# A change to a kernel

A Trainium2 kernel in raw Bass. Each change is traced through the code before it is run; then its result is given, and at the end why.

## The inputs

From the reference program:

~~~python
D_MODEL = 1024
BATCH = 1
SEQ = 512
DEPTH = 1
N_HEADS = 16
HEAD_DIM = 64
N_KV = 4
GROUP = N_HEADS // N_KV
ROPE_DIM = HEAD_DIM // 4
ROPE_THETA = 500000.0
CMP_BLOCK = 32
CMP_STRIDE = 16
CMP_HIDDEN = 4 * HEAD_DIM
SEL_BLOCK = 64
SEL_TOPK = 16
WINDOW = 512
Q_BLOCK = 128
CONV_DIM = D_MODEL
CONV_WIDTH = 31
D_FF = ((8 * D_MODEL // 3 + 255) // 256) * 256
EPS = 1e-6
SPLIT_SIZES = [N_HEADS * HEAD_DIM] + [N_KV * HEAD_DIM] * 6 + [3 * N_HEADS, CONV_DIM, CONV_DIM, D_MODEL, D_MODEL]
IN_COLS = sum(SPLIT_SIZES)
_first_inputs = first_inputs
_narrow_inputs = first_inputs
POOL_WINDOWS = (2, 4, 8, 16)
N_POOL_GROUPS = 4
POOL_WIDTH = D_MODEL // 2
POOL_GROUP = POOL_WIDTH // N_POOL_GROUPS
POOL_OUT_GROUP = D_MODEL // N_POOL_GROUPS
DN_HEADS = 8
DN_HEAD_DIM = 128
DN_WIDTH = DN_HEADS * DN_HEAD_DIM
CONV_K = 4
CHUNK = 64
D_FF_2 = 4 * D_MODEL
PLE_DIM = 256
LN_EPS = 1e-5
RMS_EPS = 1e-6
L2_EPS = 1e-6
DEEPNORM_ALPHA = (2.0 * DEPTH) ** 0.25
QKV_WIDTH = 3 * DN_WIDTH
def setup_inputs(seed=0):
    out = dict(first_inputs(seed))
    for name, value in second_inputs(seed + 1).items():
        if name != "x":
            out[name + "_2"] = value
    for name, value in third_inputs(seed + 2).items():
        if name != "x":
            out[name + "_3"] = value
    return out
def setup_inputs(seed=0):
    import zlib
    import numpy as np
    out = dict(_drawn_inputs(seed))
    spreads = {}
    factors = {'g_mix_3': 2.69, 'g_pe_3': 19.821, 'sinks_3': 4.763, 'rel_bias_3': 4.497}
    for name, (base, spread) in spreads.items():
        noise = np.random.default_rng([zlib.crc32(name.encode()), seed]).standard_normal(out[name].shape)
        drawn = base * np.exp(spread * noise) if base else spread * noise
        out[name] = __import__('jax').numpy.asarray(drawn.astype(out[name].dtype))
    for name, factor in factors.items():
        out[name] = (out[name] * factor).astype(out[name].dtype)
    return out
~~~

## The kernel

This version passes the check below. Parts that the changes do not touch are left out, as marked.

~~~python
import math
from contextlib import ExitStack
import numpy as np
import concourse.bass as bass
from concourse import mybir
F32 = mybir.dt.float32
F32R = mybir.dt.float32r
I32 = mybir.dt.int32
ALU = mybir.AluOpType
ACT = mybir.ActivationFunctionType
AX = mybir.AxisListType
P = 128
# ... lines 13 to 15 left out
TT = S // P
# ... lines 17 to 19 left out
ROPED = [12, 13, 10, 11, 8, 9, 0, 1, 2, 3, 4, 5, 6, 7]
SWAPS = ((2, 3, 4), (5, 6, 7), (8, 9), (10, 11), (12, 13))
NCMP = 31
DFF1 = 2816
NSLICE1 = DFF1 // P
NEG = -1.0e30
PLANS = {
    1: [("conv_gate", 16), ("qk", 16), ("token_major", 5), ("compress", 8), ("attn_gate", 8), ("conv_merge_gate", 8), ("conv_out", 8),
        ("attn_out", 8),
        ("ffn_up_0", 16), ("ffn_down_0", 8), ("ffn_up_1", 16), ("ffn_down_1", 8), ("ffn_up_2", 12), ("ffn_down_2", 8)],
    2: [("pool_in", 4), ("beta_a", 1), ("qkv", 24), ("pool_w", 1), ("z_gate_b", 16), ("gate_a_2", 8), ("w_out_2", 8)]
       + [(f"{n}_{q}_2", 8) for q in range(4) for n in ("up", "down")] + [("ple_2", 10)],
    3: [("qk_3", 12), ("kb_3", 1), ("v_3", 5), ("gate_a_3", 8), ("gate_b_3", 8), ("up_3", 8), ("w_o_3", 8)]
       + [(f"{n}_{q}_3", 8) for q in range(4) for n in ("up", "down")] + [("ple_3", 10)],
}
def plan(blocks):
    first, count, n = {}, {}, 0
    for b in blocks:
        for name, k in PLANS[b]:
            first[name], count[name] = n, k
            n += k
    return first, count, n, n + 2 - n % 2
def places(*named):
    at, n = {}, 0
    for name, k in named:
        at[name] = n
        n += k
    return at, n
COLS = {
    1: places(("g_mix", 8), ("conv_w", 8 * TAPS), ("conv_b", 8), ("conv_ng", 8), ("conv_nb", 8), ("b_conv_out", 8),
              ("g_ffn", 8), ("g_final", 8), ("cmp_pos", 32)),
    2: places(("ln_in_g", 8), ("ln_in_b", 8), ("pool_scale", 8), ("conv_w", 96), ("a_log", 8), ("dt_bias", 8), ("o_norm", 1),
              ("ln1_g", 8), ("ln1_b", 8), ("ln2_g", 8), ("ln2_b", 8)),
    3: places(("g_mix", 8), ("g_mlp", 8), ("g_pe", 8), ("g_final", 8), ("sinks", 8)),
}
# ... lines 55 to 61 stand in the diff
SHARED = 2 * P
N_COLS = max(n for _, n in COLS.values())
N_CONSTS = max(n for _, n in CONSTS.values())
def constants():
    c = np.zeros((3, P, N_CONSTS), np.float32)
    def put(block, name, a):
        a = np.asarray(a, np.float32).reshape(P, -1)
        at = CONSTS[block][0][name]
        c[block - 1, :, at:at + a.shape[1]] = a
    p = np.arange(P)
    k, m = p[:, None], p[None, :]
    for b in (1, 2, 3):
        put(b, "ident", np.eye(P))
        put(b, "ones", np.ones((P, P)))
    put(1, "swap", ((m % DH < 8) & (k == m + 8)) | ((m % DH >= 8) & (m % DH < 16) & (k == m - 8)))
    put(1, "causal", np.where(m <= k, 0.0, NEG))
    tok = np.arange(S).reshape(TT, P).T
    ends = np.arange(NCMP) * 16 + 31
    put(1, "cmp_mask", np.where(ends[None, None, :] <= tok[:, :, None], 0.0, NEG))
    put(1, "cmp_valid", tok >= 31)
    d = p % DH
    put(1, "freq", np.where(d < 16, np.float32(500000.0) ** (-(d % 8).astype(np.float32) * 2 / 16), 0.0))
    put(1, "rope_s", np.where(d < 8, -1.0, np.where(d < 16, 1.0, 0.0)))
    put(1, "half_pi", np.full(P, np.pi / 2))
# ... lines 86 to 92 stand in the diff
    put(3, "strict", k < m)
    put(3, "mask_t", np.where(k < m, 0.0, NEG))
    put(3, "minus_sum", np.where(k >= m, -1.0, 0.0))
    put(3, "minus_ones", -np.ones((P, P)))
    put(3, "turn", k + m == P - 1)
    return c
def build(nc, t, out, blocks=(1, 2, 3)):
    ctx = ExitStack()
    FIRST, COUNT, LAST, n_units = plan(blocks)
    with ctx:
        def sb(name, shape, dt=F32):
            return ctx.enter_context(nc.sbuf_tensor(name, shape, dt))
        def sem(name):
            return ctx.enter_context(nc.semaphore(name))
        psum = ctx.enter_context(nc.psum_tensor("bank", [P, 8 * 512], F32))
        bank = [psum[:, 512 * i:512 * i + 512] for i in range(8)]
        raw = sb("raw", [P, 2, 1024])
        w_hi = sb("w_hi", [P, 2, KT, P], F32R)
        w_lo = sb("w_lo", [P, 2, KT, P], F32R)
        X = sb("X", [P, KT, S])
# ... lines 113 to 119 stand in the diff
        big = sb("big", [P, BIG])
        cols = sb("cols", [P, N_COLS])
        cst = sb("cst", [P, N_CONSTS])
        tmp = sb("tmp", [P, 4, S])
        stat = sb("stat", [P, 2, S])
        HI, LO = (act[:, 0, 0], act[:, 1, 0]), (act[:, 0, 1], act[:, 1, 1])
        A, B = 0, 1
        def col(block, name, i=0, n=1):
            return cols[:, bass.ds(COLS[block][0][name] + i, n)]
        def const(block, name, n=1, i=0):
            at = CONSTS[block][0][name] + i
            return cst[:, at:at + n]
        ident, ones = const(1, "ident", 128), const(1, "ones", 128)
        IDENT_R, CAUSAL_R, CMP_MASK_R = mask_r[:, 0:P], mask_r[:, P:2 * P], mask_r[:, 2 * P:MASKS]
        def keys_padded(branch, parity, g):
            return act[:, 1, branch, 4 * parity + g].bitcast(F32)
        def score_tile(n):
            kw = (n % 4 + 1) * P
            step = kw if kw <= 256 else 512
            return psum[:, 1024 + 1024 * (n % 2):][:, 0:2 * step].rearrange("p (j k) -> p j k", j=2)[:, :, 0:kw]
        at = [MASKS]
        def region(n):
            a = at[0]
            at[0] += n
            assert at[0] <= BIG, at[0]
            return big[:, a:a + n]
        ZW = S + TAPS - 1
        Z = region(KT * ZW).rearrange("p (c t) -> p c t", t=ZW)
        Z_OUT = Z[:, :, TAPS - 1:]
        QK = region(16 * S).rearrange("p (c t) -> p c t", t=S)
        V_TOK = region(5 * TT * P).rearrange("p (u t f) -> p u t f", u=5, t=TT)
        GA = X
        SCR = region(4 * S)
        COS, SIN = SCR[:, 0:S], SCR[:, S:2 * S]
        CONV_GATE = QK[:, 0:8]
        PT = SCR.rearrange("p (b a t) -> p b a t", b=2, a=2)
        PC = region(TT * P).rearrange("p (q n) -> p q n", q=TT)
        PCT = region(2 * S).rearrange("p (b n) -> p b n", b=2)
        KC_PADDED = region(2 * NKV * NCMP).rearrange("p (b n) -> p b n", b=2)
        VC_T = region(NKV * DH)
        O_TOK = region(2 * S).rearrange("p (b q n) -> p b q n", b=2, q=TT)
        CW2K = region(2 * P).rearrange("p (c d) -> p c d", c=2)
        CW2V = region(2 * DH).rearrange("p (c d) -> p c d", c=2)
        CST = region(4)
        CMP_FACTOR = region(8).rearrange("p (b q) -> p b q", b=2)
        MX = region(16).rearrange("p (b k) -> p b k", b=2)
        SUMS = region(8).rearrange("p (b k) -> p b k", b=4)
        FACTOR = region(2)
        HID = stat.rearrange("p a t -> p (a t)")[:, 0:4 * 124].rearrange("p (m c n) -> p m c n", m=2, c=2)
        at[0] = 0
        PAD = 3
        QKV = region(24 * (S + PAD)).rearrange("p (c t) -> p c t", t=S + PAD)
# ... lines 172 to 179 stand in the diff
        BA = region(TT * 16).rearrange("p (q c) -> p q c", q=TT)
        at[0] = after_heads
        YA = region(KT * S).rearrange("p (c t) -> p c t", t=S)
        tile4 = lambda: region(S).rearrange("p (q n) -> p q n", q=TT)
        MT, TM = tile4(), tile4()
        UM, ATT, KG = ([tile4(), tile4()] for _ in range(3))
        VNEW, RHS, ST = region(P), region(P), region(P)
        XM, EG = stat[:, 0].rearrange("p (q n) -> p q n", q=TT), stat[:, 1]
        VB = tmp[:, 2:4].rearrange("p b (q n) -> p b q n", q=TT)
        spare = act_f[:, 2 * KT * S:].rearrange("p (b c t) -> p b c t", b=2, t=S)[:, :, 4:8]
        RB, QG = spare[:, :, 0:3], spare[:, :, 3]
        ROWS = RB[:, 1]
        head_rows = nc.dram_tensor("head_rows", (8, 3, S), F32, kind="Internal").ap() if 2 in blocks else None
        at[0] = 0
        QKB = region(13 * S).rearrange("p (c t) -> p c t", t=S)
        KBD = region(2 * S).rearrange("p (g t) -> p g t", t=S)
        V3 = region(5 * TT * P).rearrange("p (u t f) -> p u t f", u=5, t=TT)
        GATE_B = QKB[:, 0:KT]
        BIAS = region(8 * 256).rearrange("p (h n) -> p h n", h=8)
        LS = region(8 * S).rearrange("p (b a t) -> p b a t", b=2, a=TT)
        BIAS_T = LS[:, 1].rearrange("p a t -> p (a t)").rearrange("p (h n) -> p h n", h=8)
        GATE_A = LS.rearrange("p b a t -> p (b a) t")
        SC = region(TT * 256).rearrange("p (n k) -> p n k", n=TT)
        P3 = SC.rearrange("p n k -> p (n k)").rearrange("p (a t) -> p a t", a=2)
        PB = region(TT * 256).rearrange("p (n k) -> p n k", n=TT)
        PTB = region(TT * 256).rearrange("p (n k) -> p n k", n=TT)
        SW = region(24).rearrange("p (x n) -> p x n", x=6)
        REL, HOT, BROW = SC[:, 0, 0:8], PB.rearrange("p n k -> p (n k)")[:, 0:384], PTB.rearrange("p n k -> p (n k)")[:, 0:384]
        bias_rows = nc.dram_tensor("bias_rows", (8, 384), F32, kind="Internal").ap() if 3 in blocks else None
        params_in, consts_in = sem("params_in"), sem("consts_in")
        x_in = sem("x_in")
        w_loaded = [sem("w_loaded_even"), sem("w_loaded_odd")]
        w_hi_ready, w_lo_ready = sem("w_hi_ready"), sem("w_lo_ready")
        mm_done = sem("mm_done")
# ... lines 214 to 218 left out
        dve_step, act_step = sem("dve_step"), sem("act_step")
# ... lines 220 to 244 left out
        beta_made, sp_in, sp_log, dec_ready, gc_sum, gc_kept, rows_made, rows_tr, rows_kept, decays, rows_out = (
            sem(n) for n in ("beta_made", "sp_in", "sp_log", "dec_ready", "gc_sum", "gc_kept", "rows_made", "rows_tr", "rows_kept",
                             "decays", "rows_out"))
        rows_in = [sem("rows_in_even"), sem("rows_in_odd")]
        eg_sum, eg_done, rb_step, rb_masked, dt_done, tok_done, tokv_done, kk_done, att_ready, qg_ready = (
            sem(n) for n in ("eg_sum", "eg_done", "rb_step", "rb_masked", "dt_done", "tok_done", "tokv_done", "kk_done", "att_ready",
                             "qg_ready"))
        u_ready, t_ready, x_done, x_kept, y_done, tt_done, t_kept = (
            sem(n) for n in ("u_ready", "t_ready", "x_done", "x_kept", "y_done", "tt_done", "t_kept"))
        ks_done, r_ready, v_done, vnew_ready, ds_done, s_ready, o_done, o_sq, o_sum, o_rstd, o_kept = (
            sem(n) for n in ("ks_done", "r_ready", "v_done", "vnew_ready", "ds_done", "s_ready", "o_done", "o_sq", "o_sum", "o_rstd",
                             "o_kept"))
        class Count(dict):
            def __missing__(self, k):
                return 0
            def add(self, k, n=1):
                self[k] = self[k] + n
                return self[k]
        block = ctx.enter_context(nc.Block())
        @block.sync
        def _(sp):
            for u in range(2):
                sp.dma_start(raw[:, u], t["w"][u]).then_inc(w_loaded[u], 16)
            with sp.Fori(1, n_units // 2) as i:
                for u in range(2):
                    sp.wait_ge(w_hi_ready, 2 * i + u - 1)
                    sp.wait_ge(w_lo_ready, 2 * i + u - 1)
                    sp.dma_start(raw[:, u], t["w"][2 * i + u]).then_inc(w_loaded[u], 16)
        @block.gpsimd
        def _(pool):
            if 1 in blocks:
                pool.memset(Z[:, :, 0:TAPS - 1], 0.0).then_inc(pad_cleared, 1)
            def low_half(U, u):
                pool.wait_ge(w_hi_ready, U + 1)
                pool.tensor_tensor(w_lo[:, u], raw[:, u].rearrange("p (k n) -> p k n", k=KT),
                                   w_hi[:, u].bitcast(F32), ALU.subtract).then_inc(w_lo_ready, 1)
            def low_halves(a, b):
                with pool.Fori(a // 2, b // 2) as i:
                    for u in range(2):
                        low_half(2 * i + u, u)
            def decay_arguments(h):
                rows = RB[:, h % 2].rearrange("p x (q n) -> p x q n", q=TT)
                d = rows[:, 2]
# ... lines 288 to 294 stand in the diff
                pool.wait_ge(rb_step, 3 * h + 2)
                pool.tensor_tensor(d, d, LC[:, :, h:h + 1].to_broadcast([P, TT, P]), ALU.add).then_inc(rb_step, 1)
                pool.wait_ge(rb_step, 3 * h + 3)
                pool.tensor_tensor(RB[:, h % 2, 0:2], RB[:, h % 2, 0:2], RB[:, h % 2, 2:3].to_broadcast([P, 2, S]),
                                   ALU.add).then_inc(rb_masked, 1)
            if 2 not in blocks:
                low_halves(0, n_units)
            else:
                heads, end = FIRST["pool_w"], FIRST["pool_w"] + 18
                assert heads % 2 == 0
                low_halves(0, heads)
                low_half(heads, 0)
                decay_arguments(0)
                low_half(heads + 1, 1)
                decay_arguments(1)
                for h in range(1, 9):
                    low_half(heads + 2 * h, 0)
                    if h + 1 < 8:
                        decay_arguments(h + 1)
                    low_half(heads + 2 * h + 1, 1)
                low_halves(end, n_units)
        @block.scalar
        def _(a):
            c = Count()
            def link(ins):
                ins.then_inc(act_step, 1)
                a.wait_ge(act_step, c.add("step"))
            def load_params(b):
                a.dma_start(cols[:], t["cols"][b - 1]).then_inc(params_in, 16)
                a.dma_start(cst[:], t["consts"][b - 1]).then_inc(params_in, 16)
            def load_consts(b):
                if b in blocks:
                    a.dma_start(cst[:, SHARED:], t["consts"][b - 1][:, SHARED:]).then_inc(consts_in, 16)
            def load_cols(b):
                if b != blocks[0]:
# ... lines 330 to 434 left out
            def block_1():
# ... lines 436 to 443 left out
                a.activation(COS, COS, ACT.Sin, bias=const(1, "half_pi"), scale=-1.0).then_inc(rope_table, 1)
# ... lines 445 to 579 left out
            def block_2():
# ... lines 581 to 591 left out
                a.activation(BETA, BA[:, :, 0:8], ACT.Sigmoid).then_inc(beta_made, 1)
                tables(LOG_EXP)
                a.wait_ge(sp_in, 2)
                link(a.activation(SPA, SPS, ACT.Abs))
                link(a.activation(SPU, SPA, ACT.Exp, scale=-1.0))
                link(a.activation(EXA[:, 0], col(2, "a_log", 0, 8), ACT.Exp))
                link(a.activation(LNB, LNB, ACT.Ln))
                a.activation(SPL, SPU, ACT.Ln, bias=1.0).then_inc(sp_log, 1)
                def silu(k):
                    a.wait_ge(conv4_done, k + 1)
                    a.activation(QKV_T[:, k], QKV_T[:, k], ACT.Silu).then_inc(silu_done, 1)
                    if k < 16:
                        a.wait_ge(silu_done, k + 1)
                        if k >= 2:
                            a.wait_ge(l2_sum, k - 1)
                        a.activation(tmp[:, 2 + k % 2], QKV_T[:, k], ACT.Square).then_inc(l2_sq, 1)
                LAG = 5
                tables(SILU)
                for k in range(24):
                    U = FIRST["qkv"] + k
                    split_hi(U + 1, (U + 1) % 2)
                    a.wait_ge(mm_done, U + 1)
                    a.copy(QKV_T[:, k], bank[U % 2][:]).then_inc(act_read, 1)
                    if k >= LAG:
                        silu(k - LAG)
                    if k == 22:
                        tables(LOG_EXP)
                        a.wait_ge(l2_sum, 16)
                        a.activation(HT[:, 5:7].rearrange("p x q h -> p (x q h)"), bank[5][:, 0:64], ACT.Ln,
                                     bias=const(2, "eps")).then_inc(lr_done, 1)
                        a.wait_ge(rows_made, 2)
                        a.activation(BE, BE, ACT.Exp)
                        a.activation(EGLAST, GL, ACT.Exp)
                        a.activation(EGLC, EGLC, ACT.Exp).then_inc(decays, 1)
                        tables(SILU)
                c.add("read", 4 + 24)
                a.wait_ge(rows_kept, 3)
                a.dma_start(head_rows, ROWS[0:8]).then_inc(rows_out, 16)
                for k in range(24 - LAG, 24):
                    silu(k)
                tables(LOG_EXP)
                a.wait_ge(rows_out, 16)
                def load_rows(h):
                    if h >= 2:
# ... lines 636 to 642 stand in the diff
                    to = RB[:, h % 2, 0:2].rearrange("p x t -> p (x t)")
                    a.activation(to, to, ACT.Exp).then_inc(dt_done, 1)
                def by_token(h):
                    a.wait_ge(tok_done, 2 * h + 1)
                    if h >= 2:
                        a.wait_ge(o_done, h - 1)
                    for q in range(TT):
                        ins = a.activation(KG[h % 2][:, q], bank[2][:, q * P:q * P + P], ACT.Copy, scale=EGLC[:, q, h:h + 1])
                    ins.then_inc(tokv_done, 1)
                    a.wait_ge(tok_done, 2 * h + 2)
                    for q in range(TT):
                        ins = a.activation(VB[:, h % 2, q], bank[3][:, q * P:q * P + P], ACT.Copy, scale=BETA[:, q, h:h + 1])
                    ins.then_inc(tokv_done, 1)
                def new_values(g, n):
                    a.wait_ge(v_done, 4 * g + n + 1)
                    a.copy(VNEW, bank[6][:, P:2 * P]).then_inc(vnew_ready, 1)
                def turned(h):
                    for half in range(2):
                        a.wait_ge(tt_done, 2 * h + half + 1)
                        a.copy(TM[:, 2 * half:2 * half + 2].rearrange("p q n -> p (q n)"), bank[2 + half][:, 0:256]).then_inc(t_kept, 1)
                def pool_out(j):
                    U = FIRST["pool_w"]
                    a.wait_ge(pooled_mm, j + 1) if j < KT - 1 else a.wait_ge(mm_done, U + 1)
                    a.activation(YA[:, j], bank[j % 2][:], ACT.Copy, scale=col(2, "pool_scale", j)).then_inc(pool_scaled, 1)
                def keep_unit(g, n):
                    a.wait_ge(mm_done, FIRST["z_gate_b"] + 2 * g + n + 1)
                    if n == 0:
                        a.wait_ge(qg_ready, g + 1)
                    a.copy(Z_GATE[:, g] if n == 0 else GATE_B2[:, g], bank[1][:]).then_inc(act_read, 1)
                def o_factor(g):
                    a.wait_ge(o_done, g + 1)
                    if g:
                        a.wait_ge(o_kept, g)
                    a.activation(tmp[:, 0], bank[0][:], ACT.Square).then_inc(o_sq, 1)
                def o_root(g):
                    a.wait_ge(o_sum, g + 1)
                    link(a.activation(tmp[:, 1], bank[7][:], ACT.Ln, scale=1.0 / P, bias=const(2, "eps")))
# ... lines 680 to 864 left out
        def _(v):
            c = Count()
            def link(ins):
                ins.then_inc(dve_step, 1)
                v.wait_ge(dve_step, c.add("step"))
# ... lines 870 to 897 left out
            def split(n, make, dst):
                full, made = c["full"], c["made"]
                for k in range(n + 1):
# ... lines 901 to 904 left out
                    if k >= 1:
# ... lines 906 to 909 left out
                        v.tensor_tensor(LO[dst][:, j], tmp[:, j % 2], HI[dst][:, j].bitcast(F32), ALU.subtract)\
# ... lines 911 to 955 left out
            def gated_operands(name, dst):
# ... lines 957 to 959 left out
                with v.Fori(0, n) as i:
# ... lines 961 to 969 left out
                    v.tensor_tensor(lo, tmp[:, 3], hi.bitcast(F32), ALU.subtract).then_inc(lo_made, 1)
# ... lines 971 to 973 left out
            def block_1():
# ... lines 975 to 980 left out
                link(v.tensor_scalar(ang, ang, const(1, "freq"), None, ALU.mult))
# ... lines 982 to 985 left out
                parts.append(2 * np.pi - sum(parts))
# ... lines 987 to 1023 left out
                link(v.tensor_scalar(SIN, SIN, const(1, "rope_s"), None, ALU.mult))
                def blocks_with_positions(m):
                    full = tmp[:, 2:4].rearrange("p a t -> p (a t)")[:, 0:8 * 124]
                    v.wait_ge(pair_keys_in, 16 * 16)
                    for half in range(2):
# ... lines 1029 to 1038 left out
                        v.tensor_tensor(lo, full, hi.bitcast(F32), ALU.subtract).then_inc(blocks_made, 1)
# ... lines 1040 to 1051 left out
                for q in range(TT):
                    link(v.tensor_scalar(V_TOK[:, 4, q, 0:NH], V_TOK[:, 4, q, 0:NH], const(1, "cmp_valid", 1, q), None, ALU.mult))
                for dst, name, width in ((IDENT_R, "ident", P), (CAUSAL_R, "causal", P), (CMP_MASK_R, "cmp_mask", TT * NCMP)):
                    v.tensor_copy(dst, const(1, name, width)).then_inc(masks_made, 1)
# ... lines 1056 to 1077 left out
                def per_row(x):
                    return x.unsqueeze(2).to_broadcast([P, TT, NCMP])
                def compressed_shift(h):
# ... lines 1081 to 1085 left out
                    v.tensor_tensor(PC[:, :, 0:NCMP], sc, per_row(CST), ALU.subtract).then_inc(c_shifted, 1)
# ... lines 1087 to 1133 left out
                with v.Fori(0, 4) as i:
                    for u in range(2):
# ... lines 1136 to 1148 left out
                        v.tensor_tensor(lo, z, hi.bitcast(F32), ALU.subtract).then_inc(lo_made, 1)
# ... lines 1150 to 1175 left out
            def to_operand(src, dst, k):
                v.tensor_copy(HI[dst][:, k], src).then_inc(hi_made, 1)
                v.wait_ge(hi_made, c.add("made"))
                v.tensor_tensor(LO[dst][:, k], src, HI[dst][:, k].bitcast(F32), ALU.subtract).then_inc(lo_made, 1)
            def squared_relu(name, dst):
# ... lines 1181 to 1183 left out
                with v.Fori(0, 4) as i:
                    for u in range(2):
# ... lines 1186 to 1197 left out
                        v.tensor_tensor(lo, stat[:, u], hi.bitcast(F32), ALU.subtract).then_inc(lo_made, 1)
# ... lines 1199 to 1202 left out
            def block_2():
                next_block(2)
                v.memset(QKV[:, :, 0:PAD], 0.0).then_inc(dve_step, 1)
                v.memset(U_POOL[:, :, 0:16], 0.0).then_inc(dve_step, 1)
                v.memset(WIN[:, :, 0:16], 0.0).then_inc(gated_2, 1)
                v.wait_ge(dve_step, c.add("step", 2))
# ... lines 1209 to 1213 left out
                for g in range(4):
# ... lines 1215 to 1221 left out
                    link(v.tensor_tensor(src[:, 16:32], src[:, 16:32], const(2, "per_count", 16), ALU.mult) if w == 16 else
                         v.tensor_tensor(src[:, 16:16 + w], src[:, 16:16 + w], const(2, "per_count", w), ALU.mult))
                    link(v.tensor_scalar(src[:, 16 + w:], src[:, 16 + w:], 1.0 / w, None, ALU.mult))
                    link(v.tensor_tensor(WIN[:, 0, 16:], src[:, 16:], U_POOL[:, g, 16:], ALU.subtract))
                    to_operand(WIN[:, 0, 16:], B, g)
                    v.wait_ge(lo_made, c["made"])
                v.wait_ge(tok_kept, 6 if 1 in blocks else 1)
                v.wait_ge(beta_made, 1)
                v.tensor_tensor(SPS, BA[:, :, 8:16], col(2, "dt_bias", 0, 8).unsqueeze(1).to_broadcast([P, TT, 8]),
                                ALU.add).then_inc(sp_in, 1)
                v.tensor_scalar(LNB, BETA, 1e-30, None, ALU.max).then_inc(sp_in, 1)
                v.wait_ge(sp_log, 1)
                link(v.tensor_scalar(SPW, SPU, 1.0, None, ALU.add))
                link(v.tensor_scalar(SPW, SPW, -1.0, 1e-30, ALU.add, ALU.max))
                link(v.reciprocal(SPW, SPW))
                link(v.tensor_tensor(SPW, SPW, SPU, ALU.mult))
                link(v.tensor_tensor(SPL, SPL, SPW, ALU.mult))
                link(v.tensor_scalar(SPW, SPU, -0.5, 1.0, ALU.mult, ALU.add))
                link(v.tensor_tensor(SPW, SPW, SPU, ALU.mult))
                link(v.tensor_tensor(SPL, SPL, SPW, ALU.max))
                link(v.scalar_tensor_tensor(SPL, SPS, 0.0, SPL, ALU.max, ALU.add))
                v.scalar_tensor_tensor(DEC, SPL, -1.0, EXA[:, 0:1].to_broadcast([P, TT, 8]), ALU.mult, ALU.mult)\
                 .then_inc(dec_ready, 1)
                def conv4(i):
                    v.wait_ge(act_read, reads + 5 + 2 * i + 2)
                    for j in range(4):
                        for b in range(2):
                            k = 2 * i + b
                            src = QKV[:, k, j:j + S]
                            w = col(2, "conv_w", 4 * k + j)
                            if j:
                                v.wait_ge(conv4_tap, 6 * i + 2 * j + b - 1)
                            if j == 0:
                                v.tensor_scalar(tmp[:, b], src, w, None, ALU.mult).then_inc(conv4_tap, 1)
                            elif j < 3:
                                v.scalar_tensor_tensor(tmp[:, b], src, w, tmp[:, b], ALU.mult, ALU.add).then_inc(conv4_tap, 1)
                            else:
                                v.scalar_tensor_tensor(src, src, w, tmp[:, b], ALU.mult, ALU.add).then_inc(conv4_done, 1)
                    v.wait_ge(conv4_done, 2 * i + 2)
                for i in range(12):
# ... lines 1262 to 1276 stand in the diff
                        v.wait_ge(rows_tr, 1)
                        v.tensor_copy(ROWS[0:8, 0], bank[2][0:8, :]).then_inc(rows_kept, 1)
                        v.tensor_copy(ROWS[0:8, 1], bank[3][0:8, :]).then_inc(rows_kept, 1)
                        v.tensor_copy(ROWS[0:8, 2], bank[6][0:8, :]).then_inc(rows_kept, 1)
                c.add("act_read", 29)
                v.wait_ge(decays, 1)
                link(v.tensor_scalar(BE, BE, -1.0, None, ALU.mult))
                def level(i, n=2):
                    return const(2, "levels", 128, 128 * i).unsqueeze(1).to_broadcast([P, n, P])
                def quads(x):
                    return x.rearrange("p (q n) -> p q n", q=TT)
                identities = ident.unsqueeze(1).to_broadcast([P, 2, P])
                def turn(h, half):
                    p = slice(2 * half, 2 * half + 2)
                    v.transpose(TM[:, p].rearrange("p q n -> p (q n)"), UM[h % 2][:, p].rearrange("p q n -> p (q n)"))\
                     .then_inc(t_ready, 1)
                def first_level(h, half):
                    p = slice(2 * half, 2 * half + 2)
                    v.wait_ge(kk_done, 2 * h + 1)
                    v.wait_ge(dt_done, h + 1)
                    link(v.tensor_tensor(MT[:, p], quads(bank[4])[:, p], quads(RB[:, h % 2, 0])[:, p], ALU.mult))
                    link(v.tensor_tensor(XM[:, p], MT[:, p], level(0), ALU.mult))
                    if h >= 2:
                        v.wait_ge(o_done, h - 1)
                    v.tensor_tensor(UM[h % 2][:, p], identities, XM[:, p], ALU.subtract).then_inc(u_ready, 1)
                    v.wait_ge(u_ready, 14 * h + half + 1)
                    turn(h, half)
                def scores_decayed(h):
                    b = h % 2
                    v.wait_ge(kk_done, 2 * h + 2)
                    v.tensor_tensor(ATT[b], quads(bank[5]), quads(RB[:, b, 1]), ALU.mult).then_inc(att_ready, 1)
                    v.wait_ge(eg_done, h + 1)
                    v.tensor_tensor(QG[:, b], QKV_T[:, h], EG, ALU.mult).then_inc(qg_ready, 1)
                def masked(h, l):
# ... lines 1311 to 1314 left out
                def wider(h, l):
                    for half in range(2):
                        p = slice(2 * half, 2 * half + 2)
                        v.wait_ge(y_done, 12 * h + 2 * (l - 1) + half + 1)
                        v.tensor_tensor(UM[h % 2][:, p], UM[h % 2][:, p], quads(bank[4 + half])[:, 0:2],
                                        ALU.subtract).then_inc(u_ready, 1)
# ... lines 1321 to 1323 left out
                def residual(g, n):
                    v.wait_ge(ks_done, 3 * g + n)
                    v.wait_ge(tokv_done, 2 * g + 2)
                    v.scalar_tensor_tensor(RHS, bank[6][:, 0:P], BE[:, n, g:g + 1], VB[:, g % 2, n], ALU.mult, ALU.add)\
                     .then_inc(r_ready, 1)
                def new_state(g, n):
# ... lines 1330 to 1332 left out
                    else:
                        v.wait_ge(s_ready, 3 * g + n)
                        v.scalar_tensor_tensor(ST, ST, EGLAST[:, n, g:g + 1], bank[7][:, 0:P], ALU.mult, ALU.add)\
# ... lines 1336 to 1372 left out
                with v.Fori(0, 4) as i:
                    for u in range(2):
# ... lines 1375 to 1389 left out
                        v.tensor_tensor(lo, o, hi.bitcast(F32), ALU.subtract).then_inc(lo_made, 1)
# ... lines 1391 to 1427 left out
            def block_3():
# ... lines 1429 to 1438 left out
                def softplus(m):
# ... lines 1440 to 1445 left out
                    v.tensor_tensor(LS[:, h % 2, st, 0:P], LS[:, h % 2, st, 0:P], const(3, "strict", 128), ALU.mult)\
# ... lines 1447 to 1456 left out
                def window_scores(h):
# ... lines 1458 to 1461 left out
                    link(v.tensor_tensor(SC[:, 2:4], bank[3].rearrange("p (n k) -> p n k", n=2),
                                         BIAS[:, h:h + 1].to_broadcast([P, 2, 256]), ALU.add))
# ... lines 1464 to 1493 left out
                with v.Fori(0, 4) as i:
                    for u in range(2):
# ... lines 1496 to 1509 left out
                        v.tensor_tensor(lo, tmp[:, u], hi.bitcast(F32), ALU.subtract).then_inc(lo_made, 1)
# ... lines 1511 to 1527 left out
        def _(pe):
# ... lines 1529 to 1533 left out
            def sum_squares():
                pe.wait_ge(sq_added, c.add("sq_added", KT - 1))
                pe.matmul(bank[7][:], ones, stat[:, 1], start=True, stop=True).then_inc(sq_summed, 1)
            def mean():
                pe.wait_ge(x_summed, c.add("x_summed", KT - 1))
                pe.matmul(bank[6][:], ones, stat[:, 0], start=True, stop=True).then_inc(mean_ready, 1)
# ... lines 1540 to 1577 left out
            def token_major(name, n, between=lambda k: None):
                tok = c["tok"]
                for k in range(n + 1):
# ... lines 1581 to 1585 left out
                    if k >= 1:
# ... lines 1587 to 1589 left out
                        for q in range(TT):
                            ins = pe.transpose(bank[6 + (k - 1) % 2][:, q * P:q * P + P], stat[:, (k - 1) % 2, q * P:q * P + P], ident)
# ... lines 1592 to 1594 left out
            def block_1():
# ... lines 1596 to 1600 left out
                def swap(k):
                    if k >= 2:
                        pe.wait_ge(roped, k - 1)
                    pe.matmul(bank[2 + k % 2][:], const(1, "swap", 128), QK[:, ROPED[k]], start=True, stop=True).then_inc(swapped, 1)
# ... lines 1605 to 1670 left out
                def transposes(n):
# ... lines 1672 to 1675 left out
                    if qt == 0:
                        pe.wait_ge(c_exp, h + 1)
                        for q in range(TT):
                            to = bank[0][:, P + q * P:2 * P + q * P] if q < 3 else bank[6][:, P:2 * P]
                            pe.transpose(to, PC[:, q], ident)
                    if qt == 1:
                        pe.wait_ge(c_kept, h + 1)
                    for j in range(2):
                        for k in range(qt + 1):
                            ins = pe.transpose(bank[6 * j][:, k * P:k * P + P], tmp[:, 2 * b + j, k * P:k * P + P], ident)
# ... lines 1686 to 1700 left out
                def turn_heads(hp):
                    pe.wait_ge(combined, 8 * hp + 8)
                    for q in range(TT):
                        ins = pe.transpose(bank[3][:, q * P:q * P + P], O_TOK[:, hp % 2, q], ident)
# ... lines 1705 to 1754 left out
                    c.add("made", KT)
                made(2)
                abase, dbase = c["act_read"], c["dve_read"]
                banks_free()
                for n in range(COUNT[f"ple_{b}"]):
                    U = FIRST[f"ple_{b}"] + n
                    s, k = U % 2, n - 1 - n // 5
                    if n % 5 == 0:
                        pe.wait_ge(w_lo_ready, U + 1)
                        if n:
                            pe.wait_ge(dve_read, dbase + 4)
                        for j in range(KT):
                            ins = three(bank[2 + j // 2][:], w_hi[:, s, j], w_lo[:, s, j], HI[B][:, j % 2], LO[B][:, j % 2],
                                        j % 2 == 0, j % 2 == 1)
                        ins.then_inc(mm_done, 1)
                        continue
                    pe.wait_ge(act_read, abase + (k if k == 4 else max(k - 1, 0)))
                    unit(U, s, A)
                c.add("act_read", 8)
                c.add("dve_read", 8)
                c.add("added", 8)
            def block_2():
                next_block(2)
                mean()
                sum_squares()
                single("pool_in", act_read, A, fresh=True)
                token_major("beta_a", 1)
                def length_squares(k):
                    pe.wait_ge(l2_sq, k + 1)
                    for q in range(TT):
                        at = k // 8 * 32 + q * 8 + k % 8
                        ins = pe.matmul(bank[5][:, at:at + 1], tmp[:, 2 + k % 2, q * P:q * P + P], ones[:, 0:1], start=True, stop=True)
                    ins.then_inc(l2_sum, 1)
                def log_decays():
# ... lines 1789 to 1795 stand in the diff
                    pe.wait_ge(act_read, base + max(k - 1, 0))
                    unit(first + k, (first + k) % 2, A)
                    if 6 <= k < 22:
                        length_squares(k - 6)
                    if k == 7:
                        log_decays()
                c.add("act_read", 24)
                pe.wait_ge(rows_made, 2)
                for q in range(TT):
                    pe.transpose(bank[2][0:8, q * P:q * P + P], S1[:, q], ident)
                    pe.transpose(bank[3][0:8, q * P:q * P + P], S2[:, q], ident)
                    ins = pe.transpose(bank[6][0:8, q * P:q * P + P], GC[:, q], ident)
                ins.then_inc(rows_tr, 1)
                U = FIRST["pool_w"]
                pe.wait_ge(w_lo_ready, U + 1)
                made(4)
                banks_free()
                def pool_unit(j):
                    if j >= 2:
                        pe.wait_ge(pool_scaled, j - 1)
                    ins = three(bank[j % 2][:], w_hi[:, U % 2, j], w_lo[:, U % 2, j], HI[B][:, j // 2], LO[B][:, j // 2], True, True)
                    ins.then_inc(pooled_mm if j < KT - 1 else mm_done, 1)
                quad = [slice(p * P, p * P + P) for p in range(TT)]
                def tokens_and_scores(h):
                    q, k, val = QKV_T[:, h], QKV_T[:, 8 + h], QKV_T[:, 16 + h]
                    if h == 0:
                        pe.wait_ge(rows_kept, 3)
                        pe.wait_ge(silu_done, 24)
                    for p in range(TT):
                        ins = pe.transpose(bank[2][:, quad[p]], k[:, quad[p]], ident)
                    ins.then_inc(tok_done, 1)
                    for p in range(TT):
                        ins = pe.transpose(bank[3][:, quad[p]], val[:, quad[p]], ident)
                    ins.then_inc(tok_done, 1)
                    pe.wait_ge(u_ready, 14 * h)
# ... lines 1831 to 1857 left out
                def level_turn(h):
                    for half in range(2):
                        pe.wait_ge(u_ready, 14 * h + 11 + half)
                        for j in range(2):
                            ins = pe.transpose(bank[2 + half][:, quad[j]], UM[h % 2][:, 2 * half + j], ident)
# ... lines 1863 to 1898 left out
                for h in range(9):
# ... lines 1900 to 1935 left out
                    if h >= 1:
                        pe.wait_ge(o_sq, h)
                        pe.wait_ge(s_ready, 3 * g + 3)
                        pe.matmul(bank[7][:], ones, tmp[:, 0], start=True, stop=True).then_inc(o_sum, 1)
# ... lines 1940 to 1951 left out
            def block_3():
# ... lines 1953 to 1960 left out
                for k in range(4):
                    pe.matmul(bank[2 + k][:], const(3, "turn", 128), BIAS_T[:, 2 * k:2 * k + 2], start=True, stop=True)\
# ... lines 1963 to 1976 left out
                def suffix(m):
# ... lines 1978 to 1980 left out
                    pe.matmul(o[:, 0:P], ident, const(3, "mask_t", 128), start=False, stop=False, skip_group_check=True)
                    ins = pe.matmul(o[:, 0:w], const(3, "minus_sum", 128), LS[:, h % 2, st, 0:w], start=False, stop=st == 3,
                                    skip_group_check=True)
                    for later in range(st + 1, TT):
                        ins = pe.matmul(o[:, (later - st) * P:w], const(3, "minus_ones", 128), LS[:, h % 2, later, 0:S - P * later],
# ... lines 1986 to 2016 left out
                def window_transposes(h):
# ... lines 2018 to 2020 left out
                    for n in range(TT):
                        for j in range(1 if n == 0 else 0, 2):
                            at = (n % 2) * 256 + j * P
                            ins = pe.transpose(bank[4 + n // 2][:, at:at + P], PB[:, n, j * P:j * P + P], ident)
# ... lines 2025 to 2123 left out
def columns(z):
    c = np.zeros((3, P, N_COLS), np.float32)
    def put(block, name, a, i=0):
        at = COLS[block][0][name] + i
        c[block - 1, :, at:at + a.shape[1]] = a
    for name, key in (("g_mix", "norm_mix_g"), ("conv_b", "conv_b"), ("conv_ng", "conv_norm_g"), ("conv_nb", "conv_norm_b"),
                      ("b_conv_out", "b_conv_out"), ("g_ffn", "norm_ffn_g"), ("g_final", "norm_final_g")):
        put(1, name, vec(z[key]))
    put(1, "conv_w", z["conv_w"].reshape(TAPS, KT, P).transpose(2, 1, 0).reshape(P, KT * TAPS))
    put(1, "cmp_pos", z["cmp_k_pos"].reshape(16, P).T)
    put(1, "cmp_pos", z["cmp_v_pos"].reshape(16, P).T, 16)
    for name in ("ln_in_g", "ln_in_b", "pool_scale", "ln1_g", "ln1_b", "ln2_g", "ln2_b"):
        put(2, name, vec(z[name + "_2"]))
    put(2, "conv_w", z["conv_w_2"].reshape(4, 24, P).transpose(2, 1, 0).reshape(P, 96))
    put(2, "a_log", np.broadcast_to(z["a_log_2"].reshape(1, 8), (P, 8)))
    put(2, "dt_bias", np.broadcast_to(z["dt_bias_2"].reshape(1, 8), (P, 8)))
    put(2, "o_norm", vec(z["o_norm_w_2"]))
    for name in ("g_mix", "g_mlp", "g_pe", "g_final"):
        put(3, name, vec(z[name + "_3"]))
    put(3, "sinks", np.broadcast_to(z["sinks_3"].reshape(1, 8), (P, 8)))
    return c
def arrays_of(z, blocks=(1, 2, 3)):
    w2 = z["cmp_k_w2"].reshape(2, P, DH).transpose(1, 0, 2)
    parts = [u for b in blocks for u in {1: stream_1, 2: stream_2, 3: stream_3}[b](z)]
    n = plan(blocks)[3] - sum(len(u) for u in parts)
# ... lines 2149 to 2180 left out
~~~

## The check

Each version is built for the chip and then run in the instruction-level simulator with its race detector on. The run must end, and the outputs must be finite and agree with the reference within bounds. A version can fail by a data race, a semaphore race, a deadlock, NaN or inf, wrong values, a read of memory that it has not written, or a refusal by the build. The simulator fills memory that was never written with NaN and refuses most reads of bytes that still belong to an earlier tile.

## Change 1, to the kernel above

~~~diff
--- before.py
+++ after.py
@@ -55,7 +55,7 @@
 CONSTS = {
     1: places(("ident", 128), ("ones", 128), ("swap", 128), ("causal", 128), ("cmp_mask", 4 * NCMP), ("cmp_valid", 4),
               ("freq", 1), ("rope_s", 1), ("half_pi", 1)),
-    2: places(("ident", 128), ("ones", 128), ("levels", 7 * 128), ("sum", 128), ("mask", 128),
+    2: places(("ident", 128), ("ones", 128), ("levels", 7 * 128), ("sum", 128), ("half", 128), ("mask", 128),
               ("per_count", 16), ("eps", 1)),
     3: places(("ident", 128), ("ones", 128), ("strict", 128), ("mask_t", 128), ("minus_sum", 128), ("minus_ones", 128), ("turn", 128)),
 }
@@ -86,7 +86,8 @@
     first = (m % 2 == 1) & (k == m - 1)
     levels = [first] + [(k // w % 2 == 1) & (m // w == k // w - 1) for w in (2, 4, 8, 16, 32, 64)]
     put(2, "levels", np.stack(levels, 1))
-    put(2, "sum", k <= m)
+    put(2, "sum", 1.0 * (k <= m) - (k < 64))
+    put(2, "half", k < 64)
     put(2, "mask", np.where(k <= m, 0.0, NEG))
     put(2, "per_count", np.broadcast_to(1.0 / np.arange(1, 17), (P, 16)))
     put(2, "eps", np.full(P, 1e-6))
@@ -113,7 +114,7 @@
         with nc.sbuf_tensor("act_f", [P, 4 * KT * S], F32) as act_f:
             pass
         act = sb("act", [P, 2, 2, KT, S], F32R)
-        BIG = 21744
+        BIG = 21616
         MASKS = 2 * P + TT * NCMP
         with nc.sbuf_tensor("mask_r", [P, MASKS], F32R) as mask_r:
             pass
@@ -172,8 +173,8 @@
         QKV_T = QKV[:, :, PAD:]
         OUT2 = QKV_T[:, 16:24]
         Z_GATE, GATE_B2 = QKV_T[:, 0:8], QKV_T[:, 8:16]
-        HT = region(19 * TT * 8).rearrange("p (x q h) -> p x q h", x=19, q=TT)
-        BETA, DEC, GC, GL, LNB, LRQ, LRK, LC, S1, S2, BE, EGLC, EGLAST, SPS, SPA, SPU, SPL, SPW, EXA = (HT[:, i] for i in range(19))
+        HT = region(20 * TT * 8).rearrange("p (x q h) -> p x q h", x=20, q=TT)
+        BETA, DEC, GC, GL, LNB, LRQ, LRK, LC, S1, S2, GH, BE, EGLC, EGLAST, SPS, SPA, SPU, SPL, SPW, EXA = (HT[:, i] for i in range(20))
         after_heads = at[0]
         U_POOL = region(4 * (S + 16)).rearrange("p (c t) -> p c t", t=S + 16)
         WIN = region(2 * (S + 16)).rearrange("p (c t) -> p c t", t=S + 16)
@@ -288,7 +289,9 @@
                 pool.wait_ge(rows_in[h % 2], 16 * (h // 2 + 1))
                 pool.wait_ge(qg_ready, h)
                 pool.tensor_tensor(EG, RB[:, h % 2, 1], RB[:, h % 2, 2], ALU.add).then_inc(eg_sum, 1)
-                pool.wait_ge(eg_sum, h + 1)
+                pool.wait_ge(eg_sum, 2 * h + 1)
+                eg = EG.rearrange("p (q n) -> p q n", q=TT)
+                pool.tensor_tensor(eg, eg, GH[:, :, h:h + 1].to_broadcast([P, TT, P]), ALU.add).then_inc(eg_sum, 1)
                 pool.tensor_tensor(d, d, GC[:, :, h:h + 1].to_broadcast([P, TT, P]), ALU.subtract).then_inc(rb_step, 1)
                 pool.wait_ge(rb_step, 3 * h + 1)
                 pool.tensor_tensor(d, d, const(2, "mask", 128).unsqueeze(1).to_broadcast([P, TT, P]), ALU.add).then_inc(rb_step, 1)
@@ -636,7 +639,7 @@
                         a.wait_ge(att_ready, h - 1)
                     a.dma_start(RB[:, h % 2], head_rows[h].unsqueeze(0).to_broadcast([P, 3, S])).then_inc(rows_in[h % 2], 16)
                 def row_decay(h):
-                    a.wait_ge(eg_sum, h + 1)
+                    a.wait_ge(eg_sum, 2 * h + 2)
                     a.activation(EG, EG, ACT.Exp).then_inc(eg_done, 1)
                 def decay(h):
                     a.wait_ge(rb_masked, h + 1)
@@ -1262,15 +1265,19 @@
                     if i == 4:
                         v.wait_ge(gc_sum, 1)
                         v.tensor_copy(HT[:, 2:4].rearrange("p x q h -> p (x q h)"), bank[4][:, 0:64]).then_inc(gc_kept, 1)
+                        v.tensor_copy(GH.rearrange("p q h -> p (q h)"), bank[4][:, 64:96]).then_inc(gc_kept, 1)
                     if i == 10:
                         v.wait_ge(lr_done, 1)
-                        v.wait_ge(gc_kept, 1)
+                        v.wait_ge(gc_kept, 2)
                         v.tensor_scalar(S2, LRQ, -0.5, -0.5 * math.log(P), ALU.mult, ALU.add).then_inc(dve_step, 1)
                         v.scalar_tensor_tensor(S1, LRK, -0.5, LNB, ALU.mult, ALU.add).then_inc(dve_step, 1)
                         v.tensor_scalar(LC, LRK, -0.5, None, ALU.mult).then_inc(dve_step, 1)
-                        v.tensor_tensor(EGLC, GL, GC, ALU.subtract).then_inc(dve_step, 1)
-                        v.wait_ge(dve_step, c.add("step", 4))
-                        v.tensor_tensor(BE, GC, S1, ALU.add).then_inc(rows_made, 1)
+                        v.tensor_tensor(EGLC, GL, GH, ALU.subtract).then_inc(dve_step, 1)
+                        v.tensor_tensor(BE, GC, GH, ALU.add).then_inc(dve_step, 1)
+                        v.wait_ge(dve_step, c.add("step", 5))
+                        v.tensor_tensor(EGLC, EGLC, GC, ALU.subtract).then_inc(dve_step, 1)
+                        v.tensor_tensor(BE, BE, S1, ALU.add).then_inc(rows_made, 1)
+                        v.wait_ge(dve_step, c.add("step", 1))
                         v.tensor_tensor(EGLC, EGLC, LC, ALU.add).then_inc(rows_made, 1)
                     conv4(i)
                     if i == 10:
@@ -1789,7 +1796,8 @@
                     pe.wait_ge(dec_ready, 1)
                     dec = DEC.rearrange("p q h -> p (q h)")
                     pe.matmul(bank[4][:, 0:32], const(2, "sum", 128), dec, start=True, stop=True)
-                    pe.matmul(bank[4][:, 32:64], ones, dec, start=True, stop=True).then_inc(gc_sum, 1)
+                    pe.matmul(bank[4][:, 32:64], ones, dec, start=True, stop=True)
+                    pe.matmul(bank[4][:, 64:96], const(2, "half", 128), dec, start=True, stop=True).then_inc(gc_sum, 1)
                 first, base = FIRST["qkv"], c["act_read"]
                 banks_free()
                 for k in range(24):
~~~

### Trace

1. The hunks, in order.
   - `CONSTS[2]` gains `("half", 128)` between `sum` and `mask`.
   - `constants()` changes `sum` and adds `put(2, "half", k < 64)`.
   - `BIG` goes from 21744 to 21616.
   - `HT` grows from 19 to 20 planes, with `GH` at index 10.
   - GpSimd `decay_arguments`: a second add into `EG`, with `eg_sum` now two per head.
   - ScalarE `row_decay`: waits for `eg_sum` 2h+2.
   - VectorE: copies `bank[4][:, 64:96]` to `GH`, `gc_kept` reaches 2, `BE` is built in two steps and `EGLC` in three, and `dve_step` and `rows_made` are touched.
   - TensorE: a third matmul into bank 4 columns 64..95; `gc_sum` moves onto it.

2. Space. Block 2 constants now take 128+128+896+128+128+128+16+1 = 1553 floats, up from 1425. Block 1 takes 643 and block 3 takes 896, so `N_CONSTS` grows by 128 floats, or 512 bytes a partition. `BIG` loses 128 floats, so the sum is unchanged.
   Does every layout still fit 21616?
   - Block 2: QKV 24·515 = 12360, HT 640 gives 13000 (`after_heads`). The pool layout ends at 13000+2112+1056+64 = 16232. The other one is 13000+4096 (YA)+1024 (MT, TM)+3072 (UM, ATT, KG)+384 = 21576, which fits.
   - Block 1, with 31 taps: 380+4336+8192+2560+2048+512+1024+248+256+1024+256+128+4+8+16+8+2 = 21002, which fits.
   - Block 3: 6656+1024+2560+2048+4096+3·1024+24 = 19480, which fits.
   `assert at[0] <= BIG` holds in all three.

3. Names in `HT`. The list has ten names up to `S2`, then `GH`, then nine from `BE` to `EXA`, making 20. `HT[:, 2:4]` is still GC and GL, and `HT[:, 5:7]` is still LRQ and LRK. The unpacking matches.

4. `eg_sum`. For h = 0, the first add makes 1, `pool.wait_ge(eg_sum, 1)` orders the second add after it, and the second makes 2. `row_decay(0)` waits for 2. For h = 3, the adds make 7 and 8; the waits are 7 and 8. For h = 7, they make 15 and 16; the waits are 15 and 16. Both increments come from GpSimd. The wait between the adds covers the warning of the Trainium skill (GPSIMD Engine Reference) that consecutive Pool instructions are no barrier between cores. Overwriting `EG` is held by `pool.wait_ge(qg_ready, h)`. The operands are all in SBUF, legal for GpSimd.

5. Is `GH` written before GpSimd reads it? VectorE's copy makes `gc_kept` 2, and VectorE waits for 2 before `rows_made`. TensorE waits for `rows_made` 2 before the row transposes, these lead through `rows_tr` and `rows_kept` to the `head_rows` store, `rows_out`, and the loads behind `rows_in`, which GpSimd waits for. The chain orders the read.

6. VectorE steps at i == 10. Five instructions increment `dve_step`, and `c.add("step", 5)` waits for all. `EGLC` minus GC adds a sixth; `BE` plus S1 goes to `rows_made`; the wait for one more precedes `EGLC` plus LC, which makes `rows_made` 2. Same-engine read-after-write is therefore covered by semaphores, and TensorE and ScalarE both wait for 2. No count is off.

7. Bank 4. The three matmuls write columns 0..31, 32..63 and 64..95, each with `start=True, stop=True`. The Trainium skill (PSUM) says that `first_mm` clears bits over the bank, not data, and nothing here accumulates, so the earlier columns survive. Matmuls complete in program order, so `gc_sum` on the third covers all three. VectorE reads after `gc_sum` 1. This closes.

8. The contents of the constants. `p = np.arange(P)` and `k, m = p[:, None], p[None, :]`, so `k` has shape (128, 1) and `m` has shape (1, 128). `1.0 * (k <= m) - (k < 64)` broadcasts to (128, 128), and float minus bool is allowed. Its matmul gives the prefix sum less H, where H is the sum of the chunk's first 64 decays.
   What shape is `k < 64` in `put(2, "half", k < 64)`? It contains no `m`, so it is (128, 1). `put` does `np.asarray(a, np.float32).reshape(P, -1)`, which leaves (128, 1), then `c[block - 1, :, at:at + a.shape[1]] = a`, which writes one column. The other 127 columns reserved by `places` keep the zeros of `np.zeros((3, P, N_CONSTS), np.float32)`. Neighbouring full-width entries all use `m`, `np.eye` or a full array; this one does not.

9. What the matmul then yields. `const(2, "half", 128)` is the stationary operand, and the output is `lhsT.T @ rhs`. Output partition 0 uses column 0 and gets H; partitions 1..127 use zero columns and get 0. `GH` therefore holds H on partition 0 only. These zeros are written data, so no read of unwritten memory arises.

10. Effect. Write G for the true prefix sum; stored `GC` is G − H.
   - The decay matrix uses row `GC` minus column `GC`, so H cancels and it remains right.
   - `EG` is S2 + G − H + GH. On partitions 1..127 it lacks H, so its exponential is too large by exp(−H); H is negative, as `DEC` is minus a softplus times a positive exponential. Partition 0 is right.
   - `BE` is G − H + GH + S1, with the same excess for tokens 1..127 of each chunk.
   - `EGLC` is GL − GH − GC + LC, which is too small by exp(H) on those tokens.

11. Do these factors cancel? A key from chunk n enters the state scaled by exp(H_n), and a query in chunk n+1 is scaled by exp(−H_{n+1}). The product is exp(H_n − H_{n+1}), which is 1 only if both half sums agree; they depend on the tokens. `EGLAST` is untouched, so across several chunks no telescoping occurs. Partition 0 spoils it further: token 0 of each chunk keeps its full weight in `KG` while queries of other dimensions carry exp(−H), and head dimension 0 of `QG` lacks the factor that the other 127 have. The state term of chunks 1..3 is wrong for every head with appreciable decay.

12. Could it become inf instead? For early tokens of a chunk, `EG`'s exponent approaches −H plus S2. Float32 exponentials overflow near 88, so a head whose first 64 decays sum below roughly −90 would give inf. The values of `a_log_2` and `dt_bias_2` are left out, so this stays possible but unproved.

13. Weighing. Space, names, semaphores, bank use and ordering all close. The certain fault on every schedule is the one-column `half`: `GH` is zero on 127 partitions, leaving the query, beta and key decays off by exp(∓H). Finite wrong values are the likeliest result, with overflow the lesser possibility if the decays are strong.

Verdict before the run: it gives wrong values (chance of passing: 3 in 100).

### Result

The version produced NaN or inf.

~~~text
NonfiniteError: dt.float32@big_set+12712:[[21616, 128], [1, 32]]_acted has 1523 nonfinite elements, 37.1826171875%
~~~

## Trying a fix

Step 8 found this fault. The message's offset 12712 is 12360 + 11·32, so its 32-column operand is `BE`, under `ACT.Exp`; 1523 of its 4096 elements overflow because step 10's missing H leaves the exponents large and positive. `half` needs 128 equal columns.

~~~diff
--- before.py
+++ after.py
@@ -88,5 +88,5 @@
     put(2, "levels", np.stack(levels, 1))
     put(2, "sum", 1.0 * (k <= m) - (k < 64))
-    put(2, "half", k < 64)
+    put(2, "half", np.broadcast_to(k < 64, (P, P)))
     put(2, "mask", np.where(k <= m, 0.0, NEG))
     put(2, "per_count", np.broadcast_to(1.0 / np.arange(1, 17), (P, 16)))
~~~

With `half` full, every partition of `GH` holds H. `BE` becomes G + S1, `EG` S2 + G and `EGLC` GL − G + LC, as before the change, so the excess exponent goes. The patch moves no offset, count or wait, and the 128 columns were already reserved. The remaining risk is an ordering fault that the early stop hid, in `eg_sum` or `gc_kept`, or a waiter in a left-out line; the printed chains close. Chance of passing: 93 in 100.

The patched version passed the check.

The pass confirms that a full-width `half` is enough, and no ordering fault in `eg_sum` or `gc_kept` lay behind the early stop. It does not show the result on a chip, where the patched version was not run. The patch cures the fault and gives up nothing: the recentring, the second add and the reserved columns all stay. An equally small place is the third matmul: `ones[0:64]` and `dec[0:64]` as its operands would give H on all 128 partitions without `half` (not run).

## Why change 1 failed

The matmul gives `lhsT.T @ rhs`, so each output partition takes its own column of the constant, and where the constant is read column by column, as here, a sum wanted on all 128 partitions needs 128 filled columns. `put` fills only `a.shape[1]`. Before the change `GC` held G itself, so no shift had to be added back. A chip would compute the same wrong exponents, so its results would be harmed too (not run).

The trace in hindsight. Steps 8 and 9 found the cause. The forecast failed at steps 12 and 13: step 12 weighed overflow only for `EG`, and step 13 ranked finite wrong values first without a bound.

Step 10 had already noted the excess in `BE`, yet no step followed it to `a.activation(BE, BE, ACT.Exp)`, which runs right after `a.wait_ge(rows_made, 2)`, before `EG` is formed. There the raised exponent contains a sum of up to 62 positive terms, each a softplus times `EXA`. An average near 1.4 a token reaches the limit of about 88, apart from S1. The magnitudes of the decays are not printed, so the printed code does not decide between overflow and a finite error, and step 13 had no ground to rank the finite one first.

Step 10 is right that `BE` carries the excess on tokens 1 to 127, but only tokens 1 to 62 have a positive G − H there. In `EG` the partitions are head dimensions, so partitions 1 to 127 carry the excess for every token, and tokens 0 to 62 have a positive G − H.

To carry over. When a constant is the stationary operand of a matmul, check that the array put into it fills every column whose output partition is read. If a shift of an exponent is lost that way, follow the first `Exp` that uses it and estimate the exponent's sign and size before forecasting finite values.
